# Reworking how `wkv` carries its state across the four chunks, with matching `PACE` tables

A Trainium2 kernel in Tile, reviewed for correctness before it was run.

## The reference

~~~python
import math
import numpy as np
import jax, jax.numpy as jnp
from jax import lax
D_MODEL = 1024
BATCH = 1
SEQ = 256
DEPTH = 2
HEAD_DIM = 64
ATTN_Q_HEADS = 8
ATTN_KV_HEADS = 2
ATTN_GROUP = ATTN_Q_HEADS // ATTN_KV_HEADS
ATTN_WIDTH = ATTN_Q_HEADS * HEAD_DIM
KV_WIDTH = ATTN_KV_HEADS * HEAD_DIM
WINDOW = 128
BLOCK = 128
N_BUCKETS = 32
MAX_DISTANCE = 128
RW_HEADS = 8
RW_HEAD = 64
RW_WIDTH = RW_HEADS * RW_HEAD
DECAY_RANK = 64
A_RANK = 64
V_RANK = 32
G_RANK = 128
GN_EPS = 64e-5
D_FF = 2816
ALPHA = (2 * DEPTH) ** 0.25
BETA = (8 * DEPTH) ** -0.25
LN_EPS = 1e-5
OFF_GATE_A = 0
OFF_GATE_B = D_MODEL
OFF_Q = 2 * D_MODEL
OFF_K = OFF_Q + ATTN_WIDTH
OFF_V = OFF_K + KV_WIDTH
OFF_RW = OFF_V + KV_WIDTH
RW_COLS = 3 * RW_WIDTH + DECAY_RANK + A_RANK + G_RANK
PROJ_WIDTH = OFF_RW + RW_COLS
kernel_name = 'hybrid_swa_rwkv7_macaron_deepnorm'
def layer_norm(x, g, b, eps=LN_EPS):
    xf = x.astype(jnp.float32)
    mu = jnp.mean(xf, axis=-1, keepdims=True)
    var = jnp.mean(jnp.square(xf - mu), axis=-1, keepdims=True)
    return ((xf - mu) * lax.rsqrt(var + eps) * g + b).astype(x.dtype)
def swiglu(x, w_gu, w_down):
    gate, up = jnp.split(x @ w_gu, 2, axis=-1)
    return (jax.nn.silu(gate) * up) @ w_down
def t5_bucket(n):
    max_exact = N_BUCKETS // 2
    nf = jnp.maximum(n, 1).astype(jnp.float32)
    large = max_exact + (jnp.log(nf / max_exact) / math.log(MAX_DISTANCE / max_exact)
                         * (N_BUCKETS - max_exact)).astype(jnp.int32)
    large = jnp.minimum(large, N_BUCKETS - 1)
    return jnp.where(n < max_exact, n, large)
def sliding_window_attention(q, k, v, dist_bias, sinks):
    b_, s_, _ = q.shape
    nb = s_ // BLOCK
    qb = q.reshape(b_, nb, BLOCK, ATTN_KV_HEADS, ATTN_GROUP, HEAD_DIM)
    def band(t):
        tb = t.reshape(b_, nb, BLOCK, ATTN_KV_HEADS, HEAD_DIM)
        prev = jnp.pad(tb, ((0, 0), (1, 0), (0, 0), (0, 0), (0, 0)))[:, :-1]
        return jnp.concatenate([prev, tb], axis=2)
    kb, vb = band(k), band(v)
    s = jnp.einsum('bnqhgd,bnkhd->bnhgqk', qb, kb).astype(jnp.float32) * (HEAD_DIM ** -0.5)
    qi = np.arange(BLOCK)[:, None]
    kj = np.arange(2 * BLOCK)[None, :]
    dist = qi + BLOCK - kj
    local = (dist >= 0) & (dist < WINDOW)
    first = (np.arange(nb)[:, None, None] > 0) | (kj[None] >= BLOCK)
    mask = local[None] & first
    bias = dist_bias[:, np.clip(dist, 0, WINDOW - 1)].astype(jnp.float32)
    bias = bias.reshape(ATTN_KV_HEADS, ATTN_GROUP, BLOCK, 2 * BLOCK)
    s = jnp.where(mask[None, :, None, None], s + bias, -jnp.inf)
    sink = sinks.astype(jnp.float32).reshape(ATTN_KV_HEADS, ATTN_GROUP, 1, 1)
    m = jnp.maximum(jnp.max(s, axis=-1, keepdims=True), sink)
    p = jnp.exp(s - m)
    p = p / (jnp.sum(p, axis=-1, keepdims=True) + jnp.exp(sink - m))
    o = jnp.einsum('bnhgqk,bnkhd->bnqhgd', p.astype(v.dtype), vb)
    return o.reshape(b_, s_, ATTN_WIDTH)
def wkv7_scan(r, decay, k, v, a, b):
    def step(state, inp):
        r_t, w_t, k_t, v_t, a_t, b_t = inp
        sa = jnp.einsum('bhij,bhj->bhi', state, a_t)
        state = (state * w_t[:, :, None, :] + sa[..., None] * b_t[:, :, None, :]
                 + v_t[..., None] * k_t[:, :, None, :])
        return state, jnp.einsum('bhij,bhj->bhi', state, r_t)
    xs = tuple(jnp.moveaxis(t.astype(jnp.float32), 1, 0) for t in (r, decay, k, v, a, b))
    b_, _, h_, n_ = r.shape
    s0 = jnp.zeros((b_, h_, n_, n_), jnp.float32)
    _, y = lax.scan(step, s0, xs)
    return jnp.moveaxis(y, 0, 1)
def rwkv7_mix(u, w0, w2, a0, a2, g2, k_k, k_a, r_k, gn_g, gn_b, v_first, vmix):
    b_, s_, _ = u.shape
    c = RW_WIDTH
    r = u[..., :c]
    k = u[..., c:2 * c]
    v = u[..., 2 * c:3 * c]
    o = 3 * c
    xw = u[..., o:o + DECAY_RANK]
    xa = u[..., o + DECAY_RANK:o + DECAY_RANK + A_RANK]
    xg = u[..., o + DECAY_RANK + A_RANK:]
    w = -jax.nn.softplus(-(w0 + jnp.tanh(xw) @ w2)) - 0.5
    decay = jnp.exp(-jnp.exp(w.astype(jnp.float32)))
    a = jax.nn.sigmoid(a0 + xa @ a2)
    g = jax.nn.sigmoid(xg) @ g2
    if vmix is None:
        v_first = v
    else:
        v0, v1, v2 = vmix
        v = v + (v_first - v) * jax.nn.sigmoid(v0 + (v @ v1) @ v2)
    heads = lambda t: t.reshape(b_, s_, RW_HEADS, RW_HEAD)
    kk = heads(k * k_k).astype(jnp.float32)
    kk = kk / jnp.maximum(jnp.sqrt(jnp.sum(kk * kk, axis=-1, keepdims=True)), 1e-12)
    k = k * (1.0 + (a - 1.0) * k_a)
    rh, kh, vh, ah = heads(r), heads(k), heads(v), heads(a)
    y = wkv7_scan(rh, heads(decay), kh, vh, -kk, kk * ah)
    mu = jnp.mean(y, axis=-1, keepdims=True)
    var = jnp.mean(jnp.square(y - mu), axis=-1, keepdims=True)
    y = ((y - mu) * lax.rsqrt(var + GN_EPS)).reshape(b_, s_, c) * gn_g + gn_b
    bonus = jnp.sum(rh * kh * r_k, axis=-1, keepdims=True) * vh
    y = y + bonus.reshape(b_, s_, c)
    return y * g, v_first
def token_mix(x, w_in, b_in, mu, sinks, dist_bias, w0, w2, a0, a2, g2, k_k, k_a, r_k,
              gn_g, gn_b, w_ba, w_bb, w_o, v_first, vmix):
    proj = x @ w_in + b_in
    gate_a = jax.nn.sigmoid(proj[..., OFF_GATE_A:OFF_GATE_B])
    gate_b = jax.nn.sigmoid(proj[..., OFF_GATE_B:OFF_Q])
    attn = sliding_window_attention(proj[..., OFF_Q:OFF_K], proj[..., OFF_K:OFF_V],
                                    proj[..., OFF_V:OFF_RW], dist_bias, sinks)
    u = proj[..., OFF_RW:]
    u_prev = jnp.pad(u, ((0, 0), (1, 0), (0, 0)))[:, :-1]
    u = u + (u_prev - u) * mu
    rw, v_first = rwkv7_mix(u, w0, w2, a0, a2, g2, k_k, k_a, r_k, gn_g, gn_b, v_first, vmix)
    merged = gate_a * (attn @ w_ba) + gate_b * (rw @ w_bb)
    return merged @ w_o, v_first
def setup_inputs(seed: int = 0) -> dict:
    key = jax.random.key(seed)
    ks = jax.random.split(key, 26)
    nrm = lambda k, shape, scale: jax.random.normal(k, shape, jnp.float32) * scale
    L = DEPTH
    c = RW_WIDTH
    return {
        'x': nrm(ks[0], (BATCH, SEQ, D_MODEL), 1.0),
        'ffn_w_gu': nrm(ks[1], (L, 2, D_MODEL, 2 * D_FF), D_MODEL ** -0.5),
        'ffn_w_down': nrm(ks[2], (L, 2, D_FF, D_MODEL), BETA * D_FF ** -0.5),
        'ln_g': 1.0 + nrm(ks[3], (L, 3, D_MODEL), 0.02),
        'ln_b': nrm(ks[4], (L, 3, D_MODEL), 0.02),
        'w_in': nrm(ks[5], (L, D_MODEL, PROJ_WIDTH), D_MODEL ** -0.5),
        'b_in': nrm(ks[6], (L, PROJ_WIDTH), 0.02),
        'rel_bias': nrm(ks[7], (N_BUCKETS, ATTN_Q_HEADS), 0.5),
        'attn_sinks': nrm(ks[8], (L, ATTN_Q_HEADS), 0.5),
        'shift_mu': jax.random.uniform(ks[9], (L, RW_COLS), jnp.float32),
        'rw_w0': jax.random.uniform(ks[10], (L, c), jnp.float32, -6.0, 1.0),
        'rw_w2': nrm(ks[11], (L, DECAY_RANK, c), 0.5 * DECAY_RANK ** -0.5),
        'rw_a0': nrm(ks[12], (L, c), 0.1),
        'rw_a2': nrm(ks[13], (L, A_RANK, c), 0.5 * A_RANK ** -0.5),
        'rw_g2': nrm(ks[14], (L, G_RANK, c), G_RANK ** -0.5),
        'rw_k_k': 0.85 + nrm(ks[15], (L, c), 0.02),
        'rw_k_a': 1.0 + nrm(ks[16], (L, c), 0.02),
        'rw_r_k': nrm(ks[17], (L, RW_HEADS, RW_HEAD), 0.1),
        'rw_gn_g': 1.0 + nrm(ks[18], (L, c), 0.02),
        'rw_gn_b': nrm(ks[19], (L, c), 0.02),
        'rw_v0': nrm(ks[20], (L - 1, c), 0.1),
        'rw_v1': nrm(ks[21], (L - 1, c, V_RANK), c ** -0.5),
        'rw_v2': nrm(ks[22], (L - 1, V_RANK, c), 0.5 * V_RANK ** -0.5),
        'w_branch_attn': nrm(ks[23], (L, ATTN_WIDTH, D_MODEL), BETA * ATTN_WIDTH ** -0.5),
        'w_branch_rwkv': nrm(ks[24], (L, c, D_MODEL), BETA * c ** -0.5),
        'w_out': nrm(ks[25], (L, D_MODEL, D_MODEL), BETA * D_MODEL ** -0.5),
    }
def reference(x, ffn_w_gu, ffn_w_down, ln_g, ln_b, w_in, b_in, rel_bias, attn_sinks,
              shift_mu, rw_w0, rw_w2, rw_a0, rw_a2, rw_g2, rw_k_k, rw_k_a, rw_r_k,
              rw_gn_g, rw_gn_b, rw_v0, rw_v1, rw_v2, w_branch_attn, w_branch_rwkv, w_out):
    dist_bias = rel_bias[t5_bucket(jnp.arange(WINDOW, dtype=jnp.int32))].T
    v_first = None
    for l in range(DEPTH):
        x = layer_norm(ALPHA * x + 0.5 * swiglu(x, ffn_w_gu[l, 0], ffn_w_down[l, 0]),
                       ln_g[l, 0], ln_b[l, 0])
        vmix = None if l == 0 else (rw_v0[l - 1], rw_v1[l - 1], rw_v2[l - 1])
        mix, v_first = token_mix(x, w_in[l], b_in[l], shift_mu[l], attn_sinks[l], dist_bias,
                                 rw_w0[l], rw_w2[l], rw_a0[l], rw_a2[l], rw_g2[l],
                                 rw_k_k[l], rw_k_a[l], rw_r_k[l], rw_gn_g[l], rw_gn_b[l],
                                 w_branch_attn[l], w_branch_rwkv[l], w_out[l], v_first, vmix)
        x = layer_norm(ALPHA * x + mix, ln_g[l, 1], ln_b[l, 1])
        x = layer_norm(ALPHA * x + 0.5 * swiglu(x, ffn_w_gu[l, 1], ffn_w_down[l, 1]),
                       ln_g[l, 2], ln_b[l, 2])
    return x
_drawn_inputs = setup_inputs
def setup_inputs(seed=0):
    import zlib
    import numpy as np
    out = dict(_drawn_inputs(seed))
    spreads = {}
    factors = {'b_in': 8.0,
     'rel_bias': 4.979,
     'attn_sinks': 33.43,
     'rw_w2': 8.0,
     'rw_a0': 8.0,
     'rw_a2': 3.851,
     'rw_k_k': 64.0,
     'rw_k_a': 22.92,
     'rw_r_k': 4.125,
     'rw_gn_g': 37.527,
     'rw_gn_b': 31.051,
     'rw_v0': 8.0,
     'rw_v1': 5.817,
     'rw_v2': 5.836}
    for name, (base, spread) in spreads.items():
        noise = np.random.default_rng([zlib.crc32(name.encode()), seed]).standard_normal(out[name].shape)
        drawn = base * np.exp(spread * noise) if base else spread * noise
        out[name] = __import__('jax').numpy.asarray(drawn.astype(out[name].dtype))
    for name, factor in factors.items():
        out[name] = (out[name] * factor).astype(out[name].dtype)
    return out
~~~

## The kernel before

This version passed the check below.

Parts that the change does not touch are left out, as marked.

~~~python
import math
import numpy as np
import concourse.bass as bass
import concourse.tile as tile
from concourse import mybir
from concourse._compat import with_exitstack
F32 = mybir.dt.float32
F32R = mybir.dt.float32r
AF = mybir.ActivationFunctionType
ALU = mybir.AluOpType
AX = mybir.AxisListType
P = 128
S = 256
NT = 2
D = 1024
KD = D // P
ALL = slice(None)
DEPTH = 2
DFF = 2816
KF = DFF // P
ALPHA = (2 * DEPTH) ** 0.25
LN_EPS = 1e-5
GN_EPS = 64e-5
H = 8
C = 64
N_BUCKETS = 32
MAX_DISTANCE = 128
NEG = -1e30
DECAY = math.exp(-0.5)
SPARE = (None, ("tp", "wG"), None, ("tp", "wuv", "wbkt"), None, ("tp", "war", "wbk"), ("pp", "rwh", "rwl"))
HT_TAGS = ("mr", "mk", "ma", "mep", "men", "mg", "cum", "mv", "gt0", "gt1", "gt2", "oTh")
PACE = [
    (22, 2, 6, 1, 4, 0, 4, 0, 0, 1, 2, 0, 5, 0, 1, 0, 5, 0, 2, 0, 1, 0, 3, 2, 0, 0, 0, 0, 1, 0, 2, 0, 0, 3, 6, 6),
    (6, 10, 2, 0, 2, 5, 1, 2, 2, 0, 0, 2, 0, 0, 0, 3, 3, 6, 0, 0, 0, 3, 0, 4, 0, 0, 0, 0, 0, 2, 0, 0, 4, 0, 10, 4, 6),
]
ATT = (6, 10, 11, 14, 22, 28, 31, 31, 33, 38, 43, 50, 50, 54, 54, 61)
HEAD = (1, 3)
VEC, VCOLS = {}, 0
for _n, _k in (("gates", 16), ("w0", 4), ("a0", 4), ("v0", 4), ("q", 4), ("kv", 2), ("u", 14), ("mu", 14), ("k_k", 4),
               ("k_a", 4), ("r_k", 4), ("gn_g", 4), ("gn_b", 4)):
    VEC[_n], VCOLS = VCOLS, VCOLS + _k
NHALF = VEC["q"]
class Trunk:
    def __init__(self, tc, ctx, ap):
        self.tc, self.nc, self.ap = tc, tc.nc, ap
        PS = bass.MemoryType.PSUM
        pool = lambda name, bufs, **kw: ctx.enter_context(tc.tile_pool(name=name, bufs=bufs, **kw))
        self.const = pool("const", 1)
        self.wp = pool("wp", 3)
        self.pp = pool("pp", 1)
        self.tp = pool("tp", 2)
        self.acc = pool("acc", 4, space=PS)
        self.sm = pool("sm", 3, space=PS)
        self.yp = pool("yp", 1, space=PS)
        self.dram = pool("dram", 1, space=bass.MemoryType.DRAM)
        self.n = self.nspare = 0
        self.first = []
        nc = self.nc
        self.ident = self.const.tile([P, P], F32, tag="ident", name="ident")
        self.nhalf = self.const.tile([P, 1], F32, tag="nhalf", name="nhalf")
        nc.gpsimd.memset(self.nhalf, -0.5)
    def nm(self, s):
        self.n += 1
        return f"{s}_{self.n}"
    def chunk(self, src, shape=(1, D), swap=False, deep=False, fine=1, apart=False):
        nc = self.nc
        raw = self.wp.tile([P, 1024], F32, tag="raw", name=self.nm("raw"), bufs=3)
        spare = None
        if deep:
            spare = SPARE[self.nspare % len(SPARE)]
            self.nspare += 1
        if spare is None:
            wh = self.wp.tile([P, 1024], F32R, tag="wh", name=self.nm("wh"), bufs=3)
            wl = self.wp.tile([P, 1024], F32R, tag="wl", name=self.nm("wl"), bufs=3)
        elif len(spare) == 3:
            wh, wl = (getattr(self, spare[0]).tile([P, 1024], F32R, tag=t, name=self.nm("ws"), bufs=1) for t in spare[1:])
        else:
            w2 = self.tp.tile([P, 2, 1024], F32R, tag=spare[1], name=self.nm("ws"), bufs=1)
            wh, wl = w2[:, 0], w2[:, 1]
        if shape[0] == 1:
            dst = raw
        elif len(shape) == 2:
            dst = raw.rearrange("p (a b) -> p a b", a=shape[0])
        else:
            dst = raw.rearrange("p (a b c) -> p a b c", a=shape[0], b=shape[1])
        if apart:
            return raw, dst, wh, wl
        if isinstance(src, list):
            for ix, s in src:
                nc.sync.dma_start(dst[ix], s)
        else:
            nc.sync.dma_start(dst, src)
        if swap:
            for h in range(2):
                rv = raw.rearrange("p (k h i d) -> p h k i d", k=4, h=2, i=2)[:, h]
                hv, lv = (w.rearrange("p (k i h d) -> p h k i d", k=4, h=2, i=2)[:, h] for w in (wh, wl))
                nc.scalar.copy(hv, rv)
                nc.vector.tensor_sub(lv, rv, hv.bitcast(F32))
            return wh, wl
        nc.scalar.copy(wh, raw)
        for i in range(fine):
            c = slice(i * 1024 // fine, (i + 1) * 1024 // fine)
            nc.vector.tensor_sub(wl[:, c], raw[:, c], wh[:, c].bitcast(F32))
        return wh, wl
    def after(self, ins, prev):
        if prev is not None:
            self.tc.add_manual_dep(ins.ins, prev.ins.name, mybir.DependencyInfo(
                mybir.DependencyClass.NoSync, mybir.DependencyReason.DATA), reason="order")
    def in_order(self, behind=None):
        last = [behind]
        def mm(*args, **kw):
            ins = self.nc.tensor.matmul(*args, **kw)
            self.after(ins, last[0])
            last[0] = ins
        return mm
    def mm3(self, out, a, b, start, stop):
        mm = self.nc.tensor.matmul
        mm(out, a[0], b[0], start=start, stop=False)
        mm(out, a[0], b[1], start=False, stop=False)
        mm(out, a[1], b[0], start=False, stop=stop)
    def split_T(self, x_sb, t, dst, k0, nk):
        nc = self.nc
        xh, xl = dst
        for k in range(0, nk, 4):
            m = min(4, nk - k)
            ps = self.sm.tile([P, 4, P], F32, tag="sm", name=self.nm("tr"))
            for i in range(m):
                nc.tensor.transpose(ps[:, i, :], x_sb[:, (k + i) * P:(k + i + 1) * P], self.ident)
            o = (slice(None), slice(k0 + k, k0 + k + m), slice(t * P, (t + 1) * P))
            nc.scalar.copy(xh[o], ps[:, :m, :])
            nc.vector.tensor_sub(xl[o], ps[:, :m, :], xh[o].bitcast(F32))
    def new_xT(self):
        return (self.pp.tile([P, KD, S], F32R, tag="xTh", name=self.nm("xTh")),
                self.pp.tile([P, KD, S], F32R, tag="xTl", name=self.nm("xTl")))
    def load_x(self):
# ... lines 136 to 138 left out
        def split(h, l, r):
            nc.scalar.copy(h, r)
            nc.vector.tensor_sub(l, r, h.bitcast(F32))
        def part(k, n):
# ... lines 143 to 145 left out
        for i in (0, 2):
            rows = self.ap["ffn_w_gu"][0, 0, i * P:(i + 2) * P, :512].rearrange("(k p) c -> p k c", p=P)
            w, dst, wh, wl = self.chunk(rows, [2, 512], deep=True, apart=True)
            for k in range(2):
                c = slice(k * 512, (k + 1) * 512)
                x = part(i + k, 1)
                nc.sync.dma_start(dst[:, k, :], rows[:, k, :])
                split(*x)
                split(wh[:, c], wl[:, c], w[:, c])
            self.first.append((wh, wl))
        for k in (4, 6):
            x = part(k, 2)
            self.first.append(self.gu_chunk(0, 0, 0, k))
            split(*x)
        nc.sync.dma_start(self.ident, self.ap["ident"])
        self.x = [self.pp.tile([P, D], F32, tag=f"x{t}", name=self.nm("x")) for t in range(NT)]
# ... lines 162 to 164 left out
    def load_ln(self, l, i):
        nc = self.nc
        g = self.pp.tile([P, D], F32, tag="lng", name=self.nm("lng"))
        b = self.pp.tile([P, D], F32, tag="lnb", name=self.nm("lnb"))
# ... lines 169 to 171 left out
    def norm(self, t, psums, scale, gb, last):
        nc = self.nc
        pre = self.tp.tile([P, D], F32, tag="pre", name=self.nm("pre"))
        parts = 4 if last else 2
        st = self.tp.tile([P, 4, 6], F32, tag="lnst", name=self.nm("lnst"))[:, :parts]
        w = D // parts
        for q in range(parts):
            c, o = slice(q * w, (q + 1) * w), q * w % 512
            nc.vector.scalar_tensor_tensor(pre[:, c], psums[q * w // 512][:, o:o + w], scale / ALPHA, self.x[t][:, c],
                                           ALU.mult, ALU.add)
            nc.vector.bn_stats(st[:, q, :], pre[:, c])
        mv = self.tp.tile([P, 2], F32, tag="lnmv", name=self.nm("lnmv"))
        nc.vector.bn_aggr(mv, st)
        rs = self.tp.tile([P, 1], F32, tag="lnrs", name=self.nm("lnrs"))
        (nc.vector if last else nc.gpsimd).tensor_scalar(rs, mv[:, 1:2], LN_EPS / ALPHA ** 2, None, ALU.add)
        nc.gpsimd.tensor_tensor(rs, rs, self.nhalf, ALU.pow)
        if t == 0 and not last:
            self.xT_next, self.x_next = self.new_xT(), []
        x = self.pp.tile([P, D], F32, tag=f"x{t}", name=self.nm("x"))
        centre = lambda c: nc.vector.scalar_tensor_tensor(pre[:, c], pre[:, c], mv[:, 0:1], gb[0][:, c], ALU.subtract,
                                                          ALU.mult)
        if last:
            for h in range(2):
                centre(slice(h * 512, (h + 1) * 512))
        for q in range(4):
            c = slice(q * S, (q + 1) * S)
            if not last:
                centre(c)
            nc.vector.scalar_tensor_tensor(x[:, c], pre[:, c], rs, gb[1][:, c], ALU.mult, ALU.add)
            if last:
                nc.sync.dma_start(self.ap["out"][t * P:(t + 1) * P, c], x[:, c])
            else:
                self.split_T(x[:, c], t, self.xT_next, 2 * q, 2)
        if last:
            return
        self.x_next.append(x)
        if t == NT - 1:
            self.xT, self.x = self.xT_next, self.x_next
    def project_norm(self, lhs, nk, w, scale, gb, last, tail):
        acc = [[self.acc.tile([P, 512], F32, tag="acc", name=self.nm("acc")) for _ in range(2)] for _ in range(NT)]
# ... lines 212 to 216 left out
        for k in range(nk):
            chunks[k] = self.chunk(w[k * P:(k + 1) * P, :], deep=True)
            if k < nk - tail:
                for t in range(NT):
                    mms(k, t, (0, 1))
        for t in range(NT):
            for h in range(2):
                if last and t and h:
                    for q in (2, 3):
                        c = slice(q * S, (q + 1) * S)
# ... lines 227 to 231 left out
                for k in range(nk - tail, nk):
                    mms(k, t, (h,))
            self.norm(t, acc[t], scale, gb, last)
    def gu_chunk(self, l, f, g, c):
        rows = self.ap["ffn_w_gu"][l, f, c * P:(c + 2) * P, g * DFF:g * DFF + 512].rearrange("(k p) c -> p k c", p=P)
        return self.chunk(rows, [2, 512], deep=True, fine=1 if g else 2)
    def ffn(self, l, f, last, between=None):
# ... lines 239 to 242 left out
        for g in range(2):
            for t in range(NT):
                ps[g][t] = self.acc.tile([P, 512], F32, tag="acc", name=self.nm("acc"))
# ... lines 246 to 252 left out
            for t in range(NT):
                if g == 0:
                    hs.append(self.tp.tile([P, 512], F32, tag="h", name=self.nm("h")))
# ... lines 256 to 258 left out
        for m in range(4, KF, 2):
# ... lines 260 to 262 left out
            for g in range(2):
                acc = self.acc.tile([P, 2, S], F32, tag="acc", name=self.nm("accm"))
# ... lines 265 to 276 left out
            h = self.tp.tile([P, 2, S], F32, tag="h", name=self.nm("h"))
# ... lines 278 to 283 left out
    def load_consts(self):
        nc = self.nc
        for name in ("gmask", "lmask", "ident32", "sel", "sel2", "ones2", "rmask"):
            a = self.ap[name]
            t = self.const.tile(list(a.shape), F32, tag=name, name=name)
            nc.sync.dma_start(t, a)
            setattr(self, name, t)
        self.sbd = self.const.tile([P, 3, 2, P], F32, tag="sbd", name="sbd")
        nc.gpsimd.memset(self.sbd, 0.0)
    def load_bias(self):
        out = []
        for g in range(2):
            bm = self.pp.tile([P, 4, S], F32, tag=("lng", "lnb")[g], name=self.nm("bm"))
# ... lines 297 to 299 left out
    def load_vecs(self, l):
        vec = self.pp.tile([P, VCOLS], F32, tag="vec", name=self.nm("vec"))
# ... lines 302 to 304 left out
    def load_lora(self, l):
        nc, ap = self.nc, self.ap
        wa = self.pp.tile([P, 512], F32, tag="wa", name=self.nm("wa"))
        nc.sync.dma_start(wa[:64, :], ap["rw_w2"][l])
        nc.sync.dma_start(wa[64:, :], ap["rw_a2"][l])
        g2 = self.pp.tile([P, 512], F32, tag="g2", name=self.nm("g2"))
        nc.sync.dma_start(g2, ap["rw_g2"][l])
        v12 = None
        if l:
            v1 = self.pp.tile([P, 4, 32], F32, tag="v1", name=self.nm("v1"))
            nc.sync.dma_start(v1, ap["rw_v1"][l - 1].rearrange("(k p) r -> p k r", p=P))
            v2 = self.pp.tile([32, 512], F32, tag="v2", name=self.nm("v2"))
            nc.sync.dma_start(v2, ap["rw_v2"][l - 1])
            v12 = v1, v2
        sk = self.pp.tile([P, H], F32, tag="sink", name=self.nm("sink"))
        nc.sync.dma_start(sk, ap["attn_sinks"][l:l + 1, :].to_broadcast([P, H]))
        return wa, g2, v12, sk
    def proj_cm(self, w, cols, x, nk, put, swap=False):
        acc = [self.acc.tile([P, S], F32, tag="acc", name=self.nm("accm")) for _ in range(2)]
# ... lines 324 to 343 left out
    def m4(self, tag, dt=F32):
        return self.pp.tile([P, 4, S], dt, tag=tag, name=self.nm(tag))
    def shifted(self, acc, vec, u0, outs):
        nc = self.nc
        p1 = self.tp.tile([P, 2, S + 1], F32, tag="p1", name=self.nm("p1"), bufs=1)
# ... lines 349 to 351 left out
        d = self.tp.tile([P, 2, S], F32, tag="h", name=self.nm("d"))
# ... lines 353 to 355 left out
    def mixer(self, l):
# ... lines 357 to 361 left out
        xwa = self.tp.tile([P, S], F32, tag="wat", name=self.nm("xwa"), bufs=1)
        xg = self.tp.tile([P, S], F32, tag="wbonus", name=self.nm("xg"), bufs=1)
        sig, a, g = self.m4("cum"), self.m4("ma"), self.m4("mg")
        en = self.pp.tile([P, 4, 4, C + 1], F32, tag="men", name=self.nm("en"))
# ... lines 366 to 371 left out
        def lora():
            sides = (slice(0, 64), sig, "w0"), (slice(64, P), a, "a0")
            pair = self.in_order()
            for q in range(0, 4, 2):
                pool, tag = (self.acc, "acc") if q else (self.sm, "sm")
                ps = [pool.tile([P, 2, S], F32, tag=tag, name=self.nm("psl")) for _ in sides]
# ... lines 378 to 383 left out
            for q in range(0, 4, 2):
                pool, tag = (self.yp, "y") if q else (self.sm, "sm")
                ps = pool.tile([P, 2, S], F32, tag=tag, name=self.nm("psl"))
# ... lines 387 to 389 left out
            for q in range(0, 4, 2):
                for y in (sig, a):
                    nc.gpsimd.tensor_scalar(y[:, q:q + 2], y[:, q:q + 2], 0.5, 0.5, ALU.mult, ALU.add)
                cum = self.tp.tile([P, 2, S], F32, tag="wt0", name=self.nm("cum"), bufs=1)
# ... lines 394 to 406 left out
        kv = self.pp.tile([P, 2, S], F32, tag="wa", name=self.nm("kv"))
# ... lines 408 to 473 left out
    def first_block(self, l, vec, parts, then):
        nc = self.nc
        w = self.ap["w_in"][l]
        acc = [self.acc.tile([P, 2, S], F32, tag="acc", name=self.nm("accg")) for _ in range(NT)]
# ... lines 478 to 483 left out
        p1 = self.tp.tile([P, 4, S], F32, tag="wbp", name=self.nm("p1v"), bufs=1)
        for t in range(NT):
# ... lines 486 to 488 left out
            gt = self.tp.tile([P, 512], F32, tag="h", name=self.nm("gt"))
            nc.vector.tensor_copy(gt, acc[t].rearrange("p a b -> p (a b)"))
            ps = self.sm.tile([P, 4, P], F32, tag="sm", name=self.nm("tr"))
# ... lines 492 to 496 left out
        for h, (u0, outs) in enumerate(parts):
            pq = p1[:, 2 * h:2 * h + 2]
            d = self.tp.tile([P, 2, S], F32, tag="h", name=self.nm("d"))
# ... lines 500 to 505 left out
    def branch(self, w, br, i, x, gates, merged):
        nc = self.nc
        acc = self.acc.tile([P, 2, S], F32, tag="acc", name=self.nm("accb"))
        c = slice(i * 256, (i + 1) * 256)
        if br == 0:
            wr = w.rearrange("(h k d) c -> h d k c", h=2, d=64)
            src = [((slice(64 * h, 64 * h + 64),), wr[h][:, :, c]) for h in range(2)]
        else:
            src = w.rearrange("(k p) c -> p k c", p=P)[:, :, c]
        wh, wl = self.chunk(src, [4, 256])
        wv = [w_.rearrange("p (k c) -> p k c", k=4) for w_ in (wh, wl)]
        for j in range(2):
            for kk in range(4):
                self.mm3(acc[:, j, :], [w_[:, kk, j * P:(j + 1) * P] for w_ in wv],
                         [x_[:, kk, :] for x_ in x], kk == 0, kk == 3)
                if kk == 1 or j == 0 and kk == 3:
                    yield
        o = (ALL, slice(2 * (i % 2), 2 * (i % 2) + 2), ALL)
        gv = gates[br][i // 2][o]
        nc.vector.scalar_tensor_tensor(gv, gv, 1.0, acc, ALU.add, ALU.mult)
        if br:
            mh, ml = merged
            nc.vector.tensor_add(gv, gv, gates[0][i // 2][o])
            nc.scalar.copy(mh[i // 2][o], gv)
            nc.vector.tensor_sub(ml[i // 2][o], gv, mh[i // 2][o].bitcast(F32))
        yield
    def value_mix(self, vec, v12, v):
        nc = self.nc
        v1, v2 = v12
        ps = self.sm.tile([32, S], F32, tag="sm", name=self.nm("psv1"))
        for q in range(4):
            nc.tensor.matmul(ps, v1[:, q, :], v[:, q, :], start=q == 0, stop=q == 3)
        w = [self.tp.tile([P, 4, S], F32, tag="pre", name=self.nm("vmix")) for _ in range(2)]
        xv = w[0][:32, 3]
        nc.scalar.copy(xv, ps)
        for q in range(4):
            ps = self.sm.tile([P, S], F32, tag="sm", name=self.nm("psv2"))
            nc.tensor.matmul(ps, v2[:, q * P:(q + 1) * P], xv, start=True, stop=True)
            sg, d = w[q % 2][:, 0], w[q % 2][:, 1 + q // 2]
            nc.scalar.activation(sg, ps, AF.Tanh, bias=vec("v0", q), scale=0.5)
            nc.vector.tensor_sub(d, self.vf[:, q, :], v[:, q, :])
            nc.vector.scalar_tensor_tensor(d, sg, 1.0, d, ALU.add, ALU.mult)
            nc.vector.scalar_tensor_tensor(self.vf[:, q, :], d, 0.5, v[:, q, :], ALU.mult, ALU.add)
    def wkv(self, gi, st, rw):
        nc = self.nc
        vec = st["vec"]
        mm = nc.tensor.matmul
        sl = slice(2 * gi, 2 * gi + 2)
        r, k, v, a, g, ep = (st[n][:, sl, :] for n in ("r", "k", "v", "a", "g", "ep"))
        en = st["en"][:, sl].rearrange("p q c t -> p (q c) t")
        T = lambda shape, tag, **kw: self.tp.tile(shape, F32, tag="w" + tag, name=self.nm(tag), bufs=kw.get("bufs", 1))
        SM = lambda shape: self.sm.tile(shape, F32, tag="sm", name=self.nm("ps"))
        cv = lambda x: x.rearrange("p q (c t) -> p (q c) t", c=4)
        fl = lambda x: x.rearrange("p q t -> p (q t)")
        half = (slice(0, 64), slice(64, P))
        quad = [slice(32 * i, 32 * i + 32) for i in range(4)]
        kk = T([P, 2, S], "kk")
        for j in range(2):
            nc.vector.tensor_scalar(kk[:, j], k[:, j], vec("k_k", 2 * gi + j), None, ALU.mult)
        sq = T([P, 2, S], "t0")
        nc.scalar.activation(sq, kk, AF.Square)
        ps = SM([P, 2, 2, 2])
        for j in range(2):
            for tt in range(2):
                mm(ps[:, j, tt, :], sq[:, j, tt * P:(tt + 1) * P], self.sel2, start=True, stop=True)
        yield
        rn = T([P, 2, 2, 2], "rn")
        nc.vector.tensor_scalar(rn, ps, 1e-24, None, ALU.max)
        nc.gpsimd.tensor_tensor(rn.rearrange("p a b c -> p (a b c)"), rn.rearrange("p a b c -> p (a b c)"),
                                self.nhalf.to_broadcast([P, 8]), ALU.pow)
        kp = T([P, 2, S], "kp")
        for j in range(2):
            nc.vector.tensor_scalar(kp[:, j], a[:, j], 1.0, vec("k_a", 2 * gi + j), ALU.subtract, ALU.mult)
        nc.vector.scalar_tensor_tensor(kp, kp, 1.0, k, ALU.add, ALU.mult)
        ar, bk, bp = T([P, 2, 2, S], "ar"), T([P, 8, 2 * C], "bk"), T([P, 8, 2 * C], "bp")
        bk4 = bk.rearrange("p (q c) (s t) -> p q (c s) t", c=2, s=2)
        bkb, bkk = bk4[:, :, 0:4:3, :], bk4[:, :, 1:3, :]
        c4 = lambda x: x.rearrange("p q (a c t) -> p (q a) c t", a=2, c=2)
        nc.vector.tensor_mul(bkk, c4(kp), c4(ep))
        nc.vector.tensor_mul(cv(ar[:, 1]), cv(r), en[:, :, 1:])
        ps = SM([P, 2, S])
        for j in range(2):
            for tt in range(2):
                for hh in range(2):
                    mm(ps[half[hh], j, tt * P:(tt + 1) * P], rn[:, j, tt, hh:hh + 1].to_broadcast([P, C]), self.ident,
                       start=True, stop=True)
        yield
        nc.vector.tensor_mul(kk, kk, ps)
        nc.vector.scalar_tensor_tensor(cv(ar[:, 0]), cv(kk), -1.0, en[:, :, :C], ALU.mult, ALU.mult)
        nc.vector.tensor_mul(kk, kk, a)
        nc.vector.tensor_mul(bkb, c4(kk), c4(ep))
        rk = T([P, 2, S], "t0")
        for j in range(2):
            nc.vector.scalar_tensor_tensor(rk[:, j], r[:, j], vec("r_k", 2 * gi + j), kp[:, j], ALU.mult, ALU.mult)
        G = T([P, 2, 2, 4, 2, C], "G")
        for j in range(2):
            ps = [SM([P, 4, 2 * C]) for _ in half]
            row = self.in_order()
            for c in range(4):
                for hh in range(2):
                    row(ps[hh][:, c, :], bk[half[hh], 4 * j + c, :], ar[half[hh], :, j, c * C:(c + 1) * C],
                        start=True, stop=True)
            for hh in range(2):
                nc.vector.tensor_mul(G[:, j, hh].rearrange("p c a t -> p c (a t)"), ps[hh],
# ... lines 610 to 612 left out
        Q = [Gm[half[c2], :, c2, 0, :] for c2 in range(2)]
        qd = T([P, 8, 32], "qd")
        for i, rb in enumerate(quad):
            (nc.vector.tensor_copy if i in (2,) else nc.scalar.copy)(
                qd[rb], Gm[rb, :, i // 2, 0, 32 * (i % 2):32 * (i % 2) + 32])
        z, x, bt = T([P, 8, 32], "z"), T([P, 8, 32], "x"), T([P, 8, 32], "bt")
# ... lines 619 to 623 left out
        for lv in range(1, 5):
            nc.vector.tensor_mul(ql[lv - 1], qd, b3(self.lmask[:, lv]))
        ps = SM([P, 2, S])
        mm(ps, self.ones2, rk, start=True, stop=True)
        bonus = T([P, 2, S], "bonus")
        nc.vector.tensor_mul(bonus, v, ps)
        vs = T([P, 4, P], "kp")
        for c2 in range(2):
            nc.vector.tensor_copy(vs.rearrange("p q (c t) -> p q c t", c=2)[:, :, 1 - c2, :], c4(v)[:, :, c2, :])
        at, bkt = T([P, 4, P], "at"), T([P, 8, P], "bkt")
        uv = T([P, 4, 2, P], "uv")
        uvc = uv.rearrange("p q c i -> p (q c) i")
        def to_end(i):
            for c in range(4 * i, 4 * i + 4):
                nc.scalar.activation(bp[:, c, :], bk[:, c, :], AF.Copy, scale=en[:, c, C:])
        def token_major(i):
            ps = SM([P, 4, P])
            if i < 2:
                for c in range(4):
                    nc.tensor.transpose(ps[:, c, :], bp[:, 4 * i + c, :], self.ident)
                (nc.scalar.copy if i else nc.vector.tensor_copy)(bkt[:, 4 * i:4 * i + 4], ps)
            elif i == 2:
                for q in range(4):
                    nc.tensor.transpose(ps[:, q, :], vs[:, q], self.ident)
                nc.scalar.copy(uv[half[1], :, 0, :], ps[half[1]])
                nc.vector.tensor_copy(uv[half[0], :, 1, :], ps[half[0]])
            else:
                for q in range(4):
                    nc.tensor.transpose(ps[:, q, :], ar[:, 0, q // 2, (q % 2) * P:(q % 2 + 1) * P], self.ident)
                nc.vector.tensor_copy(at, ps)
        for lv in range(4):
            ps = SM([P, 8, 32])
            for m in range(8):
                for rb in quad:
                    mm(ps[rb, m, :], ql[lv][rb, m, :], x[rb, m, :], start=True, stop=True)
                if m == 3:
                    yield
# ... lines 661 to 664 left out
            yield
            ps = SM([P, 8, 32])
            for m in range(8):
                for rb in quad:
                    mm(ps[rb, m, :], bt[rb, m, :], z[rb, m, :], start=True, stop=True)
                if m == 3:
                    yield
            nc.vector.tensor_add(z, z, ps)
            nc.vector.transpose(fl(x), fl(z))
            yield
        ps = SM([P, 8, C])
        for m in range(8):
            j, hh, tt = m // 4, m // 2 % 2, m % 2
            for c2 in range(2):
                mm(ps[half[c2], m, :], Gm[half[1 - c2], m, c2, 0, :], uv[half[1 - c2], 2 * j + tt, c2, half[hh]],
                   start=True, stop=True)
        mv = T([P, 8, C], "kp")
        nc.scalar.copy(mv, ps)
        yield
        ps = SM([P, 8, 32])
        for m in range(8):
            for c2 in range(2):
                s0, s1 = quad[2 * c2], quad[2 * c2 + 1]
                mm(ps[s1, m, :], Gm[s0, m, c2, 0, 32:], x[s0, m, :], start=True, stop=True)
        for s1 in (quad[1], quad[3]):
            nc.scalar.copy(bt[s1], ps[s1])
        Z = T([P, 8, C], "kk")
        nc.vector.tensor_scalar(Z[:, :, :32], z, self.sel[:, 0:1], None, ALU.mult)
        for s1 in (quad[1], quad[3]):
            nc.vector.tensor_copy(Z[s1, :, 32:], z[s1])
        yield
        ps = SM([P, 8, 32])
        for m in range(8):
            for c2 in range(2):
                s0, s1 = quad[2 * c2], quad[2 * c2 + 1]
                mm(ps[s0, m, :], bt[s1, m, :], z[s1, m, :], start=True, stop=True)
        nc.scalar.copy(Z[quad[0], :, 32:], ps[quad[0]])
        nc.vector.tensor_copy(Z[quad[2], :, 32:], ps[quad[2]])
        yield
        ps = SM([P, 8, C])
        for m in range(8):
            for c2 in half:
                mm(ps[c2, m, :], Z[c2, m, :], mv[c2, m, :], start=True, stop=True)
        w2 = T([P, 8, C], "t0")
        nc.scalar.copy(w2, ps)
        yield
        w1 = T([P, 2, 2, 2, C], "bk")
        for c2 in range(2):
            ps = SM([P, 4, C])
            for j in range(2):
                for tt in range(2):
                    for hh in range(2):
                        mm(ps[half[hh], 2 * j + tt, :], at[half[c2], 2 * j + tt, half[hh]],
                           Z[half[c2], 4 * j + 2 * hh + tt, :], start=True, stop=True)
            nc.vector.tensor_copy(w1[:, :, :, c2, :].rearrange("p j a t -> p (j a) t"), ps)
            yield
        yps = self.yp.tile([P, 2, 2, P], F32, tag="y", name=self.nm("y"))
        w2v = w2.rearrange("p (jh a) t -> p jh a t", a=2)
        def outputs(tt, behind):
            ymm = self.in_order(behind)
            def with_state(j, c2):
                if tt or c2:
                    c = 2 * tt + c2
                    ymm(yps[half[c2], j, tt, :], ar[:, 1, j, c * C:(c + 1) * C], self.sbd[:, c - 1, j, :],
                        start=True, stop=False)
            def within(j, c2, hh):
                ymm(yps[half[c2], j, tt, half[hh]], Gm[:, 4 * j + 2 * hh + tt, c2, 1, :],
                    uvc[:, 4 * j + 2 * tt + c2, half[hh]], start=tt + c2 == 0, stop=tt + c2 == 0 or hh == 1)
            for j in range(2):
                for c2 in range(2):
                    with_state(j, c2)
                for hh in range(2):
                    for c2 in range(2):
                        within(j, c2, hh)
        for c in range(4):
            tt, c2 = divmod(c, 2)
            rows = half[c2]
            if c == 0:
                nc.scalar.copy(uvc[rows, c::4, :].rearrange("p j (h i) -> p j h i", h=2),
                                      w2v[rows, :, 0].rearrange("p (j h) i -> p j h i", j=2))
            else:
                s0 = self.sbd[:, c - 1]
                ps = SM([P, 2, P])
                for j in range(2):
                    mm(ps[rows, j, :], w1[:, j, tt, c2, :], s0[:, j, :], start=True, stop=True)
                yield
                u = nc.vector.tensor_tensor(uvc[rows, c::4, :].rearrange("p j (h i) -> p j h i", h=2),
                                        ps[rows].rearrange("p j (h i) -> p j h i", h=2),
                                        w2v[rows, :, tt].rearrange("p (j h) i -> p j h i", j=2), ALU.add)
            if c < 3:
                ps = SM([P, 2, C])
                for j in range(2):
                    for hh in range(2):
                        last = mm(ps[half[hh], j, :], bkt[:, 4 * j + c, half[hh]], uvc[:, 4 * j + c, half[hh]],
                                  start=True, stop=True)
                if c == 1:
                    outputs(0, last)
            else:
                outputs(1, u)
            yield
            if c < 3:
                for hh in range(2):
                    d = self.sbd[half[hh], c, :, half[hh]]
                    if c == 0:
                        nc.vector.tensor_copy(d, ps[half[hh]])
                    else:
                        for j in range(2):
                            nc.vector.scalar_tensor_tensor(d[:, j], s0[half[hh], j, half[hh]], en[half[hh], 4 * j + c, C:],
                                                           ps[half[hh], j, :], ALU.mult, ALU.add)
        y4 = yps.rearrange("p j a (h i) -> p (j a h) i", h=2)
        s1 = T([P, 8], "s1")
        nc.vector.tensor_reduce(s1, y4, AX.X, ALU.add)
        nc.vector.tensor_scalar(s1, s1, -1.0 / C, None, ALU.mult)
        yc = T([P, 8, C], "bp")
        nc.vector.tensor_tensor(yc, y4, s1.unsqueeze(2).to_broadcast([P, 8, C]), ALU.add)
        sq = T([P, 8, C], "kk")
        nc.scalar.activation(sq, yc, AF.Square)
        nc.vector.tensor_reduce(s1, sq, AX.X, ALU.add)
        nc.gpsimd.tensor_scalar(s1, s1, 1.0 / C, GN_EPS, ALU.mult, ALU.add)
        nc.gpsimd.tensor_tensor(s1, s1, self.nhalf.to_broadcast([P, 8]), ALU.pow)
        yield
        nc.vector.tensor_tensor(yc, yc, s1.unsqueeze(2).to_broadcast([P, 8, C]), ALU.mult)
        ps = SM([P, 2, S])
        for j in range(2):
            for tt in range(2):
                nc.tensor.transpose(ps[:, j, tt * P:(tt + 1) * P],
                                    yc[:, 4 * j + 2 * tt:4 * j + 2 * tt + 2, :].rearrange("p h i -> p (h i)"), self.ident)
        o = T([P, 2, S], "bk")
        for j in range(2):
            nc.scalar.activation(o[:, j], ps[:, j], AF.Identity, bias=vec("gn_b", 2 * gi + j), scale=vec("gn_g", 2 * gi + j))
        nc.vector.tensor_add(o, o, bonus)
        nc.vector.tensor_mul(o, o, g)
        nc.scalar.copy(rw[0][:, sl, :], o)
        nc.vector.tensor_sub(rw[1][:, sl, :], o, rw[0][:, sl, :].bitcast(F32))
        yield
    def attention(self, qT, kT, vT, sink, oT):
        nc = self.nc
        mm = nc.tensor.matmul
        half = (slice(0, 64), slice(64, P))
        bm = self.load_bias()
        vt = self.pp.tile([P, 2, P], F32, tag="g2", name=self.nm("vt"))
        ps = self.sm.tile([P, 2, P], F32, tag="sm", name=self.nm("ps"))
        for n in range(2):
            nc.tensor.transpose(ps[:, n, :], vT[:, n * P:(n + 1) * P], self.ident)
        nc.scalar.copy(vt, ps)
        def block(n):
            nk = (n + 1) * P
            ss = [self.tp.tile([P, 4, S], F32, tag="pre", name=self.nm("s")) for _ in half]
            mx, sm, es = (self.tp.tile([P, 8], F32, tag=t, name=self.nm(t)) for t in ("mx", "ssum", "es"))
            ni = 4 // (n + 1)
            for i in range(0, 4, ni):
                ps = [self.sm.tile([P, ni, nk], F32, tag="sm", name=self.nm("ps")) for _ in half]
                row = self.in_order()
                for j in range(ni):
                    for hh in range(2):
                        row(ps[hh][:, j, :], qT[half[hh], i + j, n * P:(n + 1) * P], kT[half[hh], :nk],
                            start=True, stop=True)
                for hh in range(2):
                    for j in range(ni):
                        h = i + j
                        g = 4 * hh + h
                        nc.vector.tensor_tensor_reduce(ss[hh][:, h, :nk], ps[hh][:, j, :], bm[hh][:, h, S - nk:], 1.0,
                                                       sink[:, g:g + 1], ALU.add, ALU.max, mx[:, g:g + 1])
                yield
            nc.vector.tensor_sub(es, sink, mx)
            nc.scalar.activation(es, es, AF.Exp)
            nc.vector.tensor_scalar(mx, mx, -1.0, None, ALU.mult)
            for hh in range(2):
                for h in range(4):
# ... lines 834 to 838 left out
            for hh in range(2):
                for h in range(4):
                    nc.vector.tensor_scalar(ss[hh][:, h, :nk], ss[hh][:, h, :nk], sm[:, 4 * hh + h:4 * hh + h + 1], None,
                                            ALU.mult)
            yield
            pv, pmm = None, self.in_order()
            for b in range(n + 1):
                pts = []
                for hh in range(2):
                    ps = self.sm.tile([P, 4, P], F32, tag="sm", name=self.nm("ps"))
                    for h in range(4):
                        nc.tensor.transpose(ps[:, h, :], ss[hh][:, h, b * P:(b + 1) * P], self.ident)
                    pt = self.tp.tile([P, 4, P], F32, tag="h", name=self.nm("pt"))
                    (nc.scalar.copy if hh else nc.vector.tensor_copy)(pt, ps)
                    pts.append(pt)
                yield
                if b == 0:
                    pv = self.sm.tile([P, 4, P], F32, tag="sm", name=self.nm("pv"))
                for hh in range(2):
                    pmm(pv[half[hh]].rearrange("p i t -> p (i t)"), vt[:, b, half[hh]],
                        pts[hh].rearrange("p i t -> p (i t)"), start=b == 0, stop=b == n)
            o = (ALL, ALL, slice(n * P, (n + 1) * P))
# ... lines 861 to 909 left out
def vector_table(d):
    out = np.zeros((DEPTH, P, VCOLS), np.float32)
    for l in range(DEPTH):
        b = d["b_in"][l]
        rows = {"gates": b[:2048], "w0": d["rw_w0"][l], "a0": d["rw_a0"][l],
                "q": b[2048:2560].reshape(2, 4, C).transpose(1, 0, 2), "kv": b[2560:2816], "u": b[2816:],
                "mu": d["shift_mu"][l], "k_k": d["rw_k_k"][l], "k_a": d["rw_k_a"][l], "r_k": d["rw_r_k"][l],
                "gn_g": d["rw_gn_g"][l], "gn_b": d["rw_gn_b"][l]}
        if l:
            rows["v0"] = d["rw_v0"][l - 1]
        for n, v in rows.items():
            v = np.asarray(v).reshape(-1, P)
            out[l, :, VEC[n]:VEC[n] + len(v)] = v.T
    return out
_INS = ["x", "ffn_w_gu", "ffn_w_down", "ln_g", "ln_b", "w_in", "attn_sinks", "rw_w2", "rw_a2", "rw_g2", "rw_v1",
        "rw_v2", "w_branch_attn", "w_branch_rwkv", "w_out"]
def kernel(**inputs):
# ... lines 927 to 936 left out
    for n, a in {**data, **consts()}.items():
        arrays[f"in_{n}_dram"] = a
        ins[n] = nc.dram_tensor(f"in_{n}_dram", a.shape, mybir.dt.from_np(a.dtype), kind="ExternalInput").ap()
    out = nc.dram_tensor("out_0_dram", (S, D), F32, kind="ExternalOutput").ap()
# ... lines 941 to 945 left out
~~~

## The change

The serial chain over chunks alternated a correction of `u`, a state update and output matmuls. The rewrite takes most of that work off the chain. It writes the state-free part of `u` straight into `uv`, computes the own contributions (`own`) of chunks 0 to 2 up front, and builds per-chunk transition matrices `rem` from `wt` and `bkt`. Each state then needs only one small matmul, a decay and an add. After that all `u` rows are corrected together, both output groups are issued, and `PACE` loses one entry per row because `wkv` yields once less.

~~~diff
--- before.py
+++ after.py
@@ -29,10 +29,10 @@
 DECAY = math.exp(-0.5)
 SPARE = (None, ("tp", "wG"), None, ("tp", "wuv", "wbkt"), None, ("tp", "war", "wbk"), ("pp", "rwh", "rwl"))
 HT_TAGS = ("mr", "mk", "ma", "mep", "men", "mg", "cum", "mv", "gt0", "gt1", "gt2", "oTh")
 PACE = [
-    (22, 2, 6, 1, 4, 0, 4, 0, 0, 1, 2, 0, 5, 0, 1, 0, 5, 0, 2, 0, 1, 0, 3, 2, 0, 0, 0, 0, 1, 0, 2, 0, 0, 3, 6, 6),
-    (6, 10, 2, 0, 2, 5, 1, 2, 2, 0, 0, 2, 0, 0, 0, 3, 3, 6, 0, 0, 0, 3, 0, 4, 0, 0, 0, 0, 0, 2, 0, 0, 4, 0, 10, 4, 6),
+    (22, 2, 6, 1, 4, 0, 4, 0, 0, 1, 2, 0, 5, 0, 1, 0, 5, 0, 2, 0, 1, 0, 3, 2, 0, 0, 0, 0, 1, 2, 0, 0, 3, 6, 6),
+    (6, 10, 2, 0, 2, 5, 1, 2, 2, 0, 0, 2, 0, 0, 0, 3, 3, 6, 0, 0, 0, 3, 0, 4, 0, 0, 0, 0, 0, 2, 0, 4, 0, 10, 4, 6),
 ]
 ATT = (6, 10, 11, 14, 22, 28, 31, 31, 33, 38, 43, 50, 50, 54, 54, 61)
 HEAD = (1, 3)
 VEC, VCOLS = {}, 0
@@ -704,10 +704,13 @@
         ps = SM([P, 8, C])
         for m in range(8):
             for c2 in half:
                 mm(ps[c2, m, :], Z[c2, m, :], mv[c2, m, :], start=True, stop=True)
-        w2 = T([P, 8, C], "t0")
-        nc.scalar.copy(w2, ps)
+        for j in range(2):
+            for c2 in range(2):
+                (nc.vector.tensor_copy if c2 else nc.scalar.copy)(
+                    uv[half[c2], 2 * j:2 * j + 2, c2, :].rearrange("p t (h i) -> p t h i", h=2),
+                    ps[half[c2], 4 * j:4 * j + 4, :].rearrange("p (h t) i -> p t h i", h=2))
         yield
         w1 = T([P, 2, 2, 2, C], "bk")
         for c2 in range(2):
             ps = SM([P, 4, C])
@@ -717,10 +720,63 @@
                         mm(ps[half[hh], 2 * j + tt, :], at[half[c2], 2 * j + tt, half[hh]],
                            Z[half[c2], 4 * j + 2 * hh + tt, :], start=True, stop=True)
             nc.vector.tensor_copy(w1[:, :, :, c2, :].rearrange("p j a t -> p (j a) t"), ps)
             yield
+        ps = SM([P, 2, P])
+        for j in range(2):
+            for hh in range(2):
+                for c in (2, 1):
+                    c2, tt = half[c % 2], c // 2
+                    mm(ps[c2, j, half[hh]], Z[c2, 4 * j + 2 * hh + tt, :], at[c2, 2 * j + tt, half[hh]],
+                       start=True, stop=True)
+        wt = T([P, 2, P], "kp")
+        nc.scalar.copy(wt, ps)
+        own = SM([P, 3, 2, C])
+        for c in range(3):
+            for j in range(2):
+                for hh in range(2):
+                    mm(own[half[hh], c, j, :], bkt[:, 4 * j + c, half[hh]], uvc[:, 4 * j + c, half[hh]],
+                       start=True, stop=True)
+        yield
+        for hh in range(2):
+            nc.vector.tensor_copy(self.sbd[half[hh], 0, :, half[hh]], own[half[hh], 0])
+        ps = SM([P, 2, 2, C])
+        for j in range(2):
+            for hh in range(2):
+                for c in (2, 1):
+                    c2 = half[c % 2]
+                    mm(ps[half[hh], c - 1, j, :], wt[c2, j, half[hh]], bkt[c2, 4 * j + c, half[hh]], start=True, stop=True)
+        rem = T([P, 2, 2, C], "t0")
+        nc.scalar.copy(rem, ps)
+        yield
+        for c in (1, 2):
+            ps = SM([P, 2, C])
+            for j in range(2):
+                for hh in range(2):
+                    mm(ps[half[hh], j, :], rem[half[hh], c - 1, j, :], self.sbd[half[hh], c - 1, j, half[hh]],
+                       start=True, stop=True)
+            new = T([P, 2, C], "sp")
+            for j in range(2):
+                for hh in range(2):
+                    nc.vector.scalar_tensor_tensor(new[half[hh], j, :], self.sbd[half[hh], c - 1, j, half[hh]],
+                                                   en[half[hh], 4 * j + c, C:], own[half[hh], c, j, :], ALU.mult, ALU.add)
+            yield
+            for hh in range(2):
+                nc.vector.tensor_add(self.sbd[half[hh], c, :, half[hh]], ps[half[hh]], new[half[hh]])
+        for tt in (0, 1):
+            ps = SM([P, 2, P])
+            for j in range(2):
+                for c2 in range(2):
+                    if tt or c2:
+                        mm(ps[half[c2], j, :], w1[:, j, tt, c2, :], self.sbd[:, 2 * tt + c2 - 1, j, :], start=True, stop=True)
+            for c2 in range(2):
+                if tt or c2:
+                    o = uvc[half[c2], 2 * tt + c2::4, :]
+                    u = nc.vector.tensor_add(o, o, ps[half[c2]])
+            if tt == 0:
+                first = u
+        yield
         yps = self.yp.tile([P, 2, 2, P], F32, tag="y", name=self.nm("y"))
-        w2v = w2.rearrange("p (jh a) t -> p jh a t", a=2)
         def outputs(tt, behind):
             ymm = self.in_order(behind)
             def with_state(j, c2):
                 if tt or c2:
@@ -735,43 +791,11 @@
                     with_state(j, c2)
                 for hh in range(2):
                     for c2 in range(2):
                         within(j, c2, hh)
-        for c in range(4):
-            tt, c2 = divmod(c, 2)
-            rows = half[c2]
-            if c == 0:
-                nc.scalar.copy(uvc[rows, c::4, :].rearrange("p j (h i) -> p j h i", h=2),
-                                      w2v[rows, :, 0].rearrange("p (j h) i -> p j h i", j=2))
-            else:
-                s0 = self.sbd[:, c - 1]
-                ps = SM([P, 2, P])
-                for j in range(2):
-                    mm(ps[rows, j, :], w1[:, j, tt, c2, :], s0[:, j, :], start=True, stop=True)
-                yield
-                u = nc.vector.tensor_tensor(uvc[rows, c::4, :].rearrange("p j (h i) -> p j h i", h=2),
-                                        ps[rows].rearrange("p j (h i) -> p j h i", h=2),
-                                        w2v[rows, :, tt].rearrange("p (j h) i -> p j h i", j=2), ALU.add)
-            if c < 3:
-                ps = SM([P, 2, C])
-                for j in range(2):
-                    for hh in range(2):
-                        last = mm(ps[half[hh], j, :], bkt[:, 4 * j + c, half[hh]], uvc[:, 4 * j + c, half[hh]],
-                                  start=True, stop=True)
-                if c == 1:
-                    outputs(0, last)
-            else:
-                outputs(1, u)
-            yield
-            if c < 3:
-                for hh in range(2):
-                    d = self.sbd[half[hh], c, :, half[hh]]
-                    if c == 0:
-                        nc.vector.tensor_copy(d, ps[half[hh]])
-                    else:
-                        for j in range(2):
-                            nc.vector.scalar_tensor_tensor(d[:, j], s0[half[hh], j, half[hh]], en[half[hh], 4 * j + c, C:],
-                                                           ps[half[hh], j, :], ALU.mult, ALU.add)
+        outputs(0, first)
+        outputs(1, u)
+        yield
         y4 = yps.rearrange("p j a (h i) -> p (j a h) i", h=2)
         s1 = T([P, 8], "s1")
         nc.vector.tensor_reduce(s1, y4, AX.X, ALU.add)
         nc.vector.tensor_scalar(s1, s1, -1.0 / C, None, ALU.mult)
~~~

## The check

The check is the build for the chip, then a run in the instruction-level simulator with its race detector on. The run must end, and the outputs must be finite and agree with the reference within bounds. The ways it can end:

A. it passes
B. a data race: two accesses to the same memory (SBUF, PSUM or DRAM) that nothing orders, a PSUM bank conflict among them
C. a semaphore race: a wait that different increments can meet, or an increment or clear that is not ordered with a wait and can change what the wait sees
D. deadlock or hang: instructions wait on each other for ever, whether the build finds the cycle, the simulator stops, or the run times out
E. NaN or inf turns up in an output or on the way
F. wrong values: finite, but they differ from the reference by more than the check allows
G. a read of memory that was never written or still holds another tile's data, or an access out of bounds
H. the build refuses the kernel: no space, an operand or instruction that the hardware rules do not allow, or a check of the builder such as low-precision accumulation
I. the chip stops the program with an error

## The review, before the run

**Algebra.** The old recurrence is u = Zᵀ(A·s + mv), followed by s' = D·s + bktᵀ·[u; v]. Substituting gives s' = D·s + (bᵀZᵀA)·s + own.
- `wt` is `Z`ᵀ`at`, and `rem` is `wt`ᵀ`bkt` with rows a-channel and columns b-channel. That is the correct lhsT for `sbd[c-1]`.
- The b rows of `bkt` lie at `half[c % 2]`, because `bkb` takes slots 0 and 3. The code uses exactly those rows.
- `own` reads `uvc` before the in-place adds, so it holds only the state-free part.
- The decay operand `en[..., 4*j+c, C:]` is unchanged. `bkt` is scaled to the chunk end, so no new overflow appears.

**Layouts.** The copy into `uv` maps m = 4j+2hh+tt through `"p (h t) i -> p t h i"`, which is right. The u rows `half[c2]` do not overlap the v rows that `token_major(2)` writes. `uvc[..., 2*tt+c2::4, :]` is [64,2,128], the same as `ps[half[c2]]`. At tt=0 only `half[1]` is written and only `half[1]` is read.

**Yields.** The old chain yielded 1+2+2+2 = 7 times. The new one yields once after `own`, once after `rem`, twice in the state loop, once after the corrections and once after the outputs, which is 6. Both `PACE` rows lose one zero, so their sums are kept.

**SBUF tags.** `wt` takes "kp" after `mv` is dead, and `rem` takes "t0" after `rk` is dead. "sp" is new and adds 512 bytes per partition. The pools look crowded and part of the listing is hidden, so some risk of overflow remains.

**PSUM slots.** `own` is 3·2·64 fp32 = 1536 bytes, one bank, held over three yields. With three "sm" slots that leaves two. The attention score pair needs two, and a pending `ps` is freed by a DVE add that is ready. `pv` plus `own` still leaves one rotating slot. No cycle found.

**Output groups.** `outputs(0, first)` and `outputs(1, u)` share the `yps` bank and use `start=True` in the same quadrants. Order within each call is pinned by `in_order`. Order between the calls rests on same-bank tracking and on priority, as before. The risk is small.

**PE row tiles against PSUM banks (least trust).** The `rem` loop issues `mm(ps[half[hh], c - 1, j, :], wt[c2, j, half[hh]], bkt[c2, 4 * j + c, half[hh]], ...)` with `c` as the innermost loop.
- For c=2 the operands start at partition 0, and for c=1 at partition 64. These are two different row tiles with K=64.
- Both write `ps[half[hh]]`, the same column tile. `ps` is [P,2,2,64], 1024 bytes, so `c - 1` selects other columns of the same bank.
- Consecutive matmuls therefore come from row tiles 0 and 64 into one bank and the same quadrants, 64 columns each, with no wait between them.

The Trainium skill, "PSUM — Partial Sum Buffer", says that different row tiles may not access one bank at the same time, that software must prevent it, and that such pairs raise a collision at four or more columns. The Trainium skill, "TensorE: Matmul & The Clock Gate", says that matmuls in different row groups start about 4 ns apart, so these two overlap.

The visible row-tiled code elsewhere avoids this. G and the attention scores use one `ps` per `half`. `w1` takes a fresh `ps` per `c2`. The quad matmuls send each row tile to its own partitions. The new `wt` loop is safe, since rows `half[c%2]` go to outputs `half[c%2]`. So is the state loop, where `hh` goes to `hh`. Only `rem` mixes row tiles in one quadrant.

Disjoint columns do not help, because the conflict is per bank and quadrant. If the simulator treats PE matmuls as strictly serial, the kernel should pass.

Chances: A 0.33, B 0.48, C 0.01, D 0.03, E 0.01, F 0.05, G 0.02, H 0.06, I 0.01.
Forecast: B.

## The result

The version failed with a data race.

~~~text
PsumBankConflict: PSUM bank conflict (core 0): PE WRITE(ps_454_3248) and the earlier PE WRITE(ps_454_3248) both use PSUM bank 6, partitions 0-31, and nothing orders them: the earlier instruction is PE instruction #2134 and engine PE is only synchronized with PE instructions through #2121. PSUM collision: two Tensor Engine matmuls from different row tiles (stationary operands at SBUF partitions 0 and 64, tiling mode 64x64) write the same PSUM bank quadrant (partitions 0-63 and 0-63) without ordering. The PE array runs different row tiles of one tiling mode concurrently; on trn2 this is NRT error 1004 (PSUM_COLLISION) at 4 or more fp32 columns per matmul and silently wrong sums at 1-2 columns. Order the two with a semaphore wait, or put them on different banks. (neuron-cc's scheduler fences such pairs, in a pass concourse does not run; Tile serializes the accesses to each PSUM bank.)
Prior Instruction I-3249 :  PE Matmult wait:S[Activation_49]>=189 out=[dt.float32@ps_454_3248_set+128:[[256, 64], [1, 64]]] in=[dt.float32@bkt_397_2586_set+256:[[1024, 64], [1, 64]], dt.float32@kp_452_3231_set:[[256, 64], [1, 64]]] start_tensor_calc=True stop_tensor_calc=True tile_size=(64, 64) tile_position=(0, 0) 
Current Instruction I-3250 :  PE Matmult out=[dt.float32@ps_454_3248_set:[[256, 64], [1, 64]]] in=[dt.float32@bkt_397_2586_set+65664:[[1024, 64], [1, 64]], dt.float32@kp_452_3231_set+16384:[[256, 64], [1, 64]]] start_tensor_calc=True stop_tensor_calc=True tile_size=(64, 64) tile_position=(64, 0) 
~~~

## The repair

A later version passed the same check. Against the failing version:

~~~diff
--- before.py
+++ after.py
@@ -733,26 +733,27 @@
         own = SM([P, 3, 2, C])
         for c in range(3):
             for j in range(2):
                 for hh in range(2):
                     mm(own[half[hh], c, j, :], bkt[:, 4 * j + c, half[hh]], uvc[:, 4 * j + c, half[hh]],
                        start=True, stop=True)
         yield
         for hh in range(2):
             nc.vector.tensor_copy(self.sbd[half[hh], 0, :, half[hh]], own[half[hh], 0])
-        ps = SM([P, 2, 2, C])
+        ps = [SM([P, 2, C]) for _ in range(2)]
         for j in range(2):
             for hh in range(2):
                 for c in (2, 1):
                     c2 = half[c % 2]
-                    mm(ps[half[hh], c - 1, j, :], wt[c2, j, half[hh]], bkt[c2, 4 * j + c, half[hh]], start=True, stop=True)
+                    mm(ps[c - 1][half[hh], j, :], wt[c2, j, half[hh]], bkt[c2, 4 * j + c, half[hh]], start=True, stop=True)
         rem = T([P, 2, 2, C], "t0")
-        nc.scalar.copy(rem, ps)
+        for c in (0, 1):
+            nc.scalar.copy(rem[:, c], ps[c])
         yield
         for c in (1, 2):
             ps = SM([P, 2, C])
             for j in range(2):
                 for hh in range(2):
                     mm(ps[half[hh], j, :], rem[half[hh], c - 1, j, :], self.sbd[half[hh], c - 1, j, half[hh]],
                        start=True, stop=True)
             new = T([P, 2, C], "sp")
             for j in range(2):
~~~

## Which parts matter

Each of these was run through the same check:

- only the part of the repair at lines 747 to 749 (from `mm(ps[half[hh], c - 1, j, :], wt[c2, j, half[hh]], bkt[c2, 4 * j + c, `) of the failing version: was refused by the build ("IndexError: slice (Some(0), Some(64), None) for dimension 0 is out of range [0, 2] for [2, 2, 64] /   line 967, in kernel: trunk_kernel(tc, out, ins) /   line 904, in trunk_kernel: lhs = t.mixer(l)")

## Why

**The fault.** The `rem` block allocates one PSUM tile, `ps = SM([P, 2, 2, C])`. It then fills both transition matrices with `c` as the innermost loop:

`mm(ps[half[hh], c - 1, j, :], wt[c2, j, half[hh]], bkt[c2, 4 * j + c, half[hh]], start=True, stop=True)`

`c2 = half[c % 2]` picks the partitions of both operands, so c=2 contracts over partitions 0-63 and c=1 over 64-127. The output partitions come from `hh` alone. The two matmuls of one (j, hh) pair are therefore different row tiles writing the same partitions. The tile is 2·2·64 fp32, or 1024 bytes, so both halves lie in one bank. The index `c - 1` changes only the columns.

**Matching the message.** A row of `bkt` has 8·128 = 1024 elements, and a row of `wt` or of `ps` has 256.
- The prior instruction reads `bkt` at +256, which is 2·128: chunk 2, partition 0. It writes `ps` at +128, which is `c - 1` = 1 and j = 0. This is j=0, hh=0, c=2, at `tile_position=(0, 0)`.
- The current one reads `bkt` at +65664 = 64·1024 + 128: chunk 1, partition 64. It reads `wt` at +16384 = 64·256, and writes `ps` at +0. This is j=0, hh=0, c=1, at `tile_position=(64, 0)`.

These are the first two matmuls of the loop. The prior one is PE #2134, and PE is known to be synchronized only through #2121. The current one is printed without a wait. Nothing separates the two writes in bank 6, and the checker reports partitions 0-31 of it.

By the same indexing each of the other three (j, hh) pairs has this conflict too. The run stopped at the first.

**The repair.** `ps = [SM([P, 2, C]) for _ in range(2)]` gives each value of `c` its own tile and so its own bank. The matmul writes `ps[c - 1][half[hh], j, :]`. Now `ps[1]` receives only row tile 0 and `ps[0]` only row tile 64. The two may still run at the same time, but never in one bank. This removes the conflict and is more than a way to quiet the check. The two `nc.scalar.copy(rem[:, c], ps[c])` copies gather the tiles into the old `rem` layout, so later readers are unchanged.

No line of the repair is unrelated. The run with only lines 747 to 749 was refused with an IndexError: on the old single tile, `ps[c - 1]` takes away the partition dimension and leaves [2, 2, 64]. That run shows that the indexing needs the allocation. It says nothing about the race. The allocation alone is not run.

With `own` still held, the two new tiles take the other two of the three "sm" slots. The passing run shows that this does not deadlock.

**Not the fault.** The `wt` loop mixes row tiles in one bank too, but it writes `ps[c2, ...]`, so each row tile keeps to its own partitions. It is unchanged in the passing version, as are the algebra, the yields, `PACE` and the output groups.

**Not settled.** The tool's note says that Tile serializes accesses to each PSUM bank, yet this same-engine pair carries no wait. The evidence does not say why. A semaphore wait between the pair, which the tool also offers, is not run. What values the failing version would have produced is not shown.

## On a chip

Yes, it would do harm. The Trainium skill, "PSUM — Partial Sum Buffer", reports as measured that two TensorE writes from different row tiles into one bank and quadrant raise error 1004 at four or more fp32 columns per matmul, and these write 64; the tool message says the same. No chip run of this kernel is shown.

## The review in hindsight

The review was right in letter and in place. The deciding step was to ask of the `rem` loop where each matmul's rows come from and where its output goes: "Both write `ps[half[hh]]`, the same column tile", with `c - 1` selecting "other columns of the same bank". It then cleared the two neighbours by the same test, `wt` because its output rows follow its operand rows and the state loop because `hh` goes to `hh`. Both stand unchanged in the version that passes.

Its open point on this fault was whether the checker treats PE matmuls as serial, which kept 0.33 on a pass. The message answers that: the checker models row tiles as concurrent. The slot count, the algebra and the yield count raised no false alarm, and the passing version leaves the algebra and the yields unchanged, though it holds one more "sm" slot.

## What to carry to other kernels

When matmuls contract over only part of the partitions, write down for each its operand start partition (row tile), its output partitions and its PSUM bank. Two different row tiles of one tiling mode must not write the same bank and the same 32-partition quadrants without a wait or an explicit drain between them, and disjoint columns do not help. Check this above all when several small results are packed into one PSUM tile with the loop over operand halves innermost. Giving each row tile its own bank is what the repair did. Letting the output partitions follow the operand partitions within one bank, as in `wt`, passed this check too, but no chip run of it is shown.
